# A change to a kernel

A Trainium2 kernel in Tile. Each change is traced through the code before it is run; then its result is given, and at the end why.

## The inputs

From the reference program:

~~~python
D_MODEL = 1024
BATCH = 1
SEQ = 512
DEPTH = 1
DEC_BATCH = 1
DEC_SEQ = 32
PAST_LEN = 512
CHUNK = 64
D_MIX = D_MODEL
RET_WIDTH = D_MIX // 2
RET_HEADS = 4
RET_DK = RET_WIDTH // RET_HEADS
RET_DV = RET_WIDTH // RET_HEADS
RET_ROPE_BASE = 10000.0
ATT_WIDTH = D_MIX - RET_WIDTH
ATT_HEADS = 8
ATT_DH = ATT_WIDTH // ATT_HEADS
ATT_ROT = ATT_DH // 4
IDX_HEADS = 8
IDX_DH = 64
IDX_ROT = IDX_DH // 4
TOPK_MAX = 256
ROPE_THETA = 500000.0
Q_BLOCK = 128
D_FF = 2816
LN_EPS = 1e-5
ALPHA = (2.0 * DEPTH) ** 0.25
BETA = (8.0 * DEPTH) ** -0.25
NEG = -1e30
IN_SIZES = (RET_WIDTH, RET_WIDTH, RET_HEADS * RET_DV, RET_HEADS * RET_DV,
            ATT_WIDTH, ATT_WIDTH, ATT_WIDTH, IDX_HEADS * IDX_DH, IDX_DH, IDX_HEADS)
IN_BETA = (1.0, 1.0, BETA, 1.0, 1.0, 1.0, BETA, 1.0, 1.0, 1.0)
D_IN = sum(IN_SIZES)
kernel_name = "hybrid_retention_dsa_streaming_encoder_step"
F32 = jnp.float32
_drawn_inputs = setup_inputs
def setup_inputs(seed: int = 0) -> dict:
    key = jax.random.key(seed)
    ks = jax.random.split(key, 32)
    nrm = jax.random.normal
    d_in_scale = jnp.asarray(np.concatenate([np.full((s,), b, np.float32) for s, b in zip(IN_SIZES, IN_BETA)]))
    return {
        'x_prompt': nrm(ks[0], (BATCH, SEQ, D_MODEL), F32),
        'x_sample': nrm(ks[1], (DEC_BATCH, DEC_SEQ, D_MODEL), F32),
        'c_prompt': nrm(ks[2], (BATCH, D_MODEL), F32),
        'c_sample': nrm(ks[3], (DEC_BATCH, D_MODEL), F32),
        'cache_k': nrm(ks[4], (DEPTH, DEC_BATCH, PAST_LEN, ATT_HEADS, ATT_DH), F32),
        'cache_v': nrm(ks[5], (DEPTH, DEC_BATCH, PAST_LEN, ATT_HEADS, ATT_DH), F32),
        'cache_idx_k': nrm(ks[6], (DEPTH, DEC_BATCH, PAST_LEN, IDX_DH), F32),
        'state_ret': nrm(ks[7], (DEPTH, DEC_BATCH, RET_HEADS, RET_DK, RET_DV), F32),
        'w_cond': nrm(ks[8], (DEPTH, D_MODEL, 9 * D_MODEL), F32) * (0.1 * D_MODEL ** -0.5),
        'b_cond': nrm(ks[9], (DEPTH, 9 * D_MODEL), F32) * 0.01,
        'ffn1_w_gate': nrm(ks[10], (DEPTH, D_MODEL, D_FF), F32) * D_MODEL ** -0.5,
        'ffn1_w_up': nrm(ks[11], (DEPTH, D_MODEL, D_FF), F32) * D_MODEL ** -0.5,
        'ffn1_w_down': nrm(ks[12], (DEPTH, D_FF, D_MODEL), F32) * (BETA * D_FF ** -0.5),
        'ln1_g': 1.0 + 0.02 * nrm(ks[13], (DEPTH, D_MODEL), F32),
        'ln1_b': 0.02 * nrm(ks[14], (DEPTH, D_MODEL), F32),
        'w_in': nrm(ks[15], (DEPTH, D_MODEL, D_IN), F32) * (D_MODEL ** -0.5) * d_in_scale,
        'w_out': nrm(ks[16], (DEPTH, D_MIX, D_MODEL), F32) * (BETA * D_MIX ** -0.5),
        'ln2_g': 1.0 + 0.02 * nrm(ks[17], (DEPTH, D_MODEL), F32),
        'ln2_b': 0.02 * nrm(ks[18], (DEPTH, D_MODEL), F32),
        'ffn2_w_gate': nrm(ks[19], (DEPTH, D_MODEL, D_FF), F32) * D_MODEL ** -0.5,
        'ffn2_w_up': nrm(ks[20], (DEPTH, D_MODEL, D_FF), F32) * D_MODEL ** -0.5,
        'ffn2_w_down': nrm(ks[21], (DEPTH, D_FF, D_MODEL), F32) * (BETA * D_FF ** -0.5),
        'ln3_g': 1.0 + 0.02 * nrm(ks[22], (DEPTH, D_MODEL), F32),
        'ln3_b': 0.02 * nrm(ks[23], (DEPTH, D_MODEL), F32),
    }
def setup_inputs(seed=0):
    import zlib
    import numpy as np
    out = dict(_drawn_inputs(seed))
    spreads = {}
    factors = {'ln2_g': 2.846, 'ln2_b': 2.875, 'ln3_g': 2.819, 'ln3_b': 2.91}
    for name, (base, spread) in spreads.items():
        noise = np.random.default_rng([zlib.crc32(name.encode()), seed]).standard_normal(out[name].shape)
        drawn = base * np.exp(spread * noise) if base else spread * noise
        out[name] = __import__('jax').numpy.asarray(drawn.astype(out[name].dtype))
    for name, factor in factors.items():
        out[name] = (out[name] * factor).astype(out[name].dtype)
    return out
~~~

## The kernel

This version passes the check below. Parts that the changes do not touch are left out, as marked.

~~~python
import math
from contextlib import ExitStack
import numpy as np
import concourse.bass as bass
import concourse.tile as tile
from concourse import mybir
from concourse._compat import with_exitstack
F32 = mybir.dt.float32
FR = mybir.dt.float32r
I32 = mybir.dt.int32
AF = mybir.ActivationFunctionType
ALU = mybir.AluOpType
NOSYNC = mybir.DependencyInfo(mybir.DependencyClass.NoSync, mybir.DependencyReason.DATA)
P = 128
D = 1024
ND = D // P
TP = 512
TS = 32
T = TP + TS
HT = T // 2
FF = 2816
NF = FF // P
ALPHA = 2.0 ** 0.25
EPS = 1e-5
NEG = -1e30
MARK = -3.4e38
GAM = [1.0 - 2.0 ** (-5.0 - h) for h in range(4)]
HALVES = ((0, HT), (HT, T))
SEGS = ((((0, HT), 0),), (((HT, TP), 0), ((TP, T), 1)))
DOWN_G = ((0, 8), (8, 15), (15, 22))
AHEAD = 3
@with_exitstack
def encoder_layer_kernel(ctx, tc, xT, cT, wc1, w_cond, b_condT, lnp, w_gu1, w_dn1, w_in, w_out, w_gu2, w_dn2,
                         ckT, cv, cikT, s0, cmat, ropes, dec, csm,
                         yT, akT, avT, ikT, st_p, st_s):
    nc = tc.nc
    ctx.enter_context(nc.allow_low_precision("operands are split exactly into two float32r parts"))
    const = ctx.enter_context(tc.tile_pool(name="const", bufs=1))
    up = ctx.enter_context(tc.tile_pool(name="up", bufs=34))
    wr = ctx.enter_context(tc.tile_pool(name="wr", bufs=3))
    wh = ctx.enter_context(tc.tile_pool(name="wh", bufs=4))
    sp = ctx.enter_context(tc.tile_pool(name="sp", bufs=4))
    sm = ctx.enter_context(tc.tile_pool(name="sm", bufs=4))
    pp = ctx.enter_context(tc.tile_pool(name="pp", bufs=4, space=bass.MemoryType.PSUM))
    def unit(name, dt=F32):
        return up.tile([P, 2, T], dt, name=name, tag="u")
    def scr(name, shape=None, dt=F32):
        return sp.tile(shape or [P, T], dt, name=name, tag="s", bufs=3)
    def half_scr(name, shape=None):
        return sp.tile(shape or [P, HT], F32, name=name, tag="t", bufs=4)
    def bank(tag, name):
        return pp.tile([P, 512], F32, name=name, tag=tag, bufs=dict(a=3, l=2, t=2, o=1)[tag])
    last = {}
    def ordered(kind, r):
        if kind in last:
            tc.add_manual_dep(r.ins, last[kind], NOSYNC, reason="order of issue")
        last[kind] = r.ins.name
    def load(*a):
        ordered("load", nc.sync.dma_start(*a))
    def mm(*a, **kw):
        ordered("pe", nc.tensor.matmul(*a, **kw))
    def turned(*a):
        ordered("pe", nc.tensor.transpose(*a))
# ... lines 64 to 66 left out
    def resume(job, base):
        n = next(job, None)
        if n is not None:
            jobs.append((base + n, job))
    def spawn(job):
        resume(job, now[0] + 1)
    def tick():
        now[0] += 1
        due = [j for t, j in jobs if t <= now[0]]
        jobs[:] = [x for x in jobs if x[0] > now[0]]
        for job in due:
            resume(job, now[0])
    c_sb = const.tile([P, ND, 2], F32, name="c_sb")
    load(c_sb, cT)
    cm = const.tile([P, 2 * P + 32], F32, name="cm")
    ident, ones, e0 = cm[:, 0:P], cm[:, P:2 * P], cm[:, 2 * P:]
    bc = const.tile([P, 72], F32, name="bc")
    modT = const.tile([P, 2, 72], F32, name="modT")
    lp = const.tile([P, 6, ND], F32, name="lp")
    cz = const.tile([P, ND, 32], F32, name="cz")
    nc.vector.memset(cz, 0.0)
    ct = const.tile([P, ND, 2], F32, name="ct")
    nc.scalar.activation(ct, c_sb, AF.Tanh, scale=0.5)
    nc.vector.tensor_scalar(ct, ct, 0.5, 0.5, op0=ALU.mult, op1=ALU.add)
    nc.vector.tensor_mul(cz[:, :, 0:2], ct, c_sb)
    def mod(r, m):
        return modT[:, r, 8 * m:8 * m + 8]
    def fetch_w(src, n, name):
        raw = wr.tile([P, ND, P], F32, name=f"wr_{name}", tag="wr")
        load(raw[:, :n, :], src)
        return raw
    def split_w(raw, n, name, lo_eng=None, pool=None, pin=False):
        if pool is None:
            hl = wh.tile([P, 2, ND, P], FR, name=f"wh_{name}", tag="wh")
            hi, lo = hl[:, 0], hl[:, 1]
        else:
            hi, lo = (pool.tile([P, ND, P], FR, name=f"wu_{name}", tag="u") for _ in range(2))
        c = nc.scalar.copy(hi[:, :n, :], raw[:, :n, :])
        if pin:
            tc.keep_in_program_order(c)
        (lo_eng or nc.gpsimd).tensor_tensor(lo[:, :n, :], raw[:, :n, :], hi[:, :n, :].bitcast(F32), op=ALU.subtract)
        return hi, lo
    def mm3(ps, hl, k, act, a, b, start, stop):
        hi, lo = hl
        mm(ps, hi[:, k, :], act[:, 0, a:b], start=start, stop=False)
        mm(ps, hi[:, k, :], act[:, 1, a:b], start=False, stop=False)
        mm(ps, lo[:, k, :], act[:, 0, a:b], start=False, stop=stop)
    stream = []
    split = []
    def ensure(n):
        while len(split) < n and stream:
            src, cnt, kw = stream.pop(0)
            split.append(split_w(fetch_w(src, cnt, "w"), cnt, "w", **kw))
    def next_w():
        ensure(1 + AHEAD)
        return split.pop(0)
    def queue_w(src, n=ND, **kw):
        stream.append((src, n, kw))
    def new_h(name):
        return [unit(f"{name}{d}", FR) for d in range(ND)]
    def k_outer(accs, act, i, step=2):
        a, b = HALVES[i]
        for k in range(ND):
            for hl, ps in accs:
                mm3(ps, hl, k, act[k], a, b, k == 0, k == ND - 1)
            if k % step == step - 1:
                tick()
    def ffn_mm(st, h, which, i):
        hls, banks = st
        if hls[which] is None:
            hls[which] = next_w()
        a, b = HALVES[i]
        ps = bank("a" if which == 0 else "lt"[i], f"gu{which}_{i}")[:, :HT]
        for k in range(ND):
            mm3(ps, hls[which], k, h[k], a, b, k == 0, k == ND - 1)
        banks[which, i] = ps
        tick()
    def ffn_act(st, hid, i):
        a, b = HALVES[i]
        pg, pu = st[1][0, i], st[1][1, i]
        t = half_scr("tnh")
        nc.scalar.activation(t, pg, AF.Tanh, scale=0.5)
        nc.vector.scalar_tensor_tensor(t, t, 1.0, pg, op0=ALU.add, op1=ALU.mult)
        nc.vector.tensor_tensor(t, t, pu, op=ALU.mult)
        nc.scalar.copy(hid[:, 0, a:b], t)
        nc.vector.tensor_tensor(hid[:, 1, a:b], t, hid[:, 0, a:b].bitcast(F32), op=ALU.subtract)
    def ffn_up(h, hid):
        st = [None, None], {}
        for which in range(2):
            for i in range(2):
                ffn_mm(st, h, which, i)
        for i in range(2):
            ffn_act(st, hid, i)
    def xv(xr, d):
        return xr[d // 2][:, d % 2, :]
    def proj_residual(act, xr, coef, order, finish, need=()):
        last = order[-1][2] - 1
        hls, banks, left = {}, {}, {}
        Q = scr("Q", [P, 2, HT])
        S = scr("S", [P, 2, HT])
        def shift(i):
            a, b = HALVES[i]
            Si, Qi = S[:, i], Q[:, i]
            nc.vector.tensor_add(Si, xv(xr, 0)[:, a:b], xv(xr, 1)[:, a:b])
            nc.vector.tensor_add(Si, Si, xv(xr, 2)[:, a:b])
            nc.vector.tensor_add(Si, Si, xv(xr, 3)[:, a:b])
            pr = sp.tile([P, HT], FR, name="shr", tag="t", bufs=4)
            nc.scalar.copy(pr, Si)
            yield 1
            pc = bank("t", "shp")
            mm(pc[:, :HT], onesr, pr, start=True, stop=True)
            c = half_scr("shc")
            nc.scalar.copy(c, pc[:, :HT])
            cb = c.unsqueeze(1).to_broadcast([P, 2, HT])
            for j in range(4):
                nc.vector.tensor_tensor(xr[j][:, :, a:b], xr[j][:, :, a:b], cb, op=ALU.subtract)
            nc.vector.scalar_tensor_tensor(Si, c, -4.0, Si, op0=ALU.mult, op1=ALU.add)
            for d in range(4):
                xe = xv(xr, d)[:, a:b]
                if d == 0:
                    nc.scalar.activation(Qi, xe, AF.Square)
                else:
                    t = half_scr("sq")
                    nc.scalar.activation(t, xe, AF.Square)
                    nc.vector.tensor_add(Qi, Qi, t)
            for d in waiting[i]:
                gather(d, i)
            waiting[i] = None
        waiting = [[], []]
        def gather(d, i):
            a, b = HALVES[i]
            x = xv(xr, d)
            t = half_scr("sq")
            nc.scalar.activation(t, x[:, a:b], AF.Square)
            nc.vector.tensor_add(S[:, i], S[:, i], x[:, a:b])
            nc.vector.tensor_add(Q[:, i], Q[:, i], t)
        for d, k0, k1, i in order:
            if (d, k0) not in hls:
                hl = next_w()
                hls.update({(d, k): (hl, k - k0) for k in range(k0, k1)})
            if (d, i) not in banks:
                banks[d, i] = bank("al"[i], f"dn{i}")
            a, b = HALVES[i]
            while i and not flags.issuperset(need):
                tick()
            ps = banks[d, i]
            for k in range(k0, k1):
                hl, e = hls[d, k]
                mm3(ps[:, :HT], hl, e, act[k], a, b, k == 0, k == last)
            if k1 - 1 < last:
                tick()
                continue
            x = xv(xr, d)
            for (sa, sb), r in SEGS[i]:
                nc.vector.scalar_tensor_tensor(x[:, sa:sb], ps[:, sa - a:sb - a], coef[r][:, d:d + 1], x[:, sa:sb],
                                               op0=ALU.mult, op1=ALU.add)
            if d == 3:
                spawn(shift(i))
            if d > 3:
                if waiting[i] is None:
                    gather(d, i)
                else:
                    waiting[i].append(d)
            if d == 7:
                spawn(finish(i, S, Q))
            tick()
    def ln_half(xr, S, Q, i):
        a, b = HALVES[i]
        pm = bank("t", "pm")
        mm(pm[:, :HT], ones, S[:, i], start=True, stop=True)
        pv = bank("t", "pv")
        mm(pv[:, :HT], ones, Q[:, i], start=True, stop=True)
        v, z = half_scr("lnv"), half_scr("lnz")
        y = sp.tile([P, HT], F32, name="lny", tag="rs", bufs=2)
        nc.scalar.activation(z, pm[:, :HT], AF.Square)
        nc.vector.scalar_tensor_tensor(v, pv[:, :HT], EPS, z, op0=ALU.add, op1=ALU.subtract)
        m = half_scr("lnm")
        nc.scalar.copy(m, pm[:, :HT])
        mean = m.unsqueeze(1).to_broadcast([P, 2, HT])
        for j in range(4):
            eng = nc.vector if j == 3 and i else nc.gpsimd
            eng.tensor_tensor(xr[j][:, :, a:b], xr[j][:, :, a:b], mean, op=ALU.subtract)
        rsqrt(v, y, z)
        return y
    def rsqrt(v, y, z):
        nc.vector.tensor_scalar(z, v.bitcast(I32), -2.0 ** -24, 0.5 * (127.0 - 0.043), op0=ALU.mult, op1=ALU.add)
        nc.scalar.activation(y, z, AF.Exp, scale=math.log(2.0))
        for f in (1.00017, 1.0):
            nc.vector.scalar_tensor_tensor(z, y, -0.5 * f, y, op0=ALU.mult, op1=ALU.mult)
            nc.vector.tensor_tensor(z, z, v, op=ALU.mult)
            nc.vector.scalar_tensor_tensor(y, z, 1.5 * f, y, op0=ALU.add, op1=ALU.mult)
    def ln_to_h(xr, G, B, name, first, gap):
        hn = []
        rs = [None, None]
        def finish(i, S, Q):
            yield 1
            rs[i] = ln_half(xr, S, Q, i)
            if i == 0:
                yield 3
                ensure(4)
                hn.extend(new_h(name))
            a0 = HALVES[i][0]
            for d in range(ND):
                if i == 0 and d == first:
                    yield gap
                x, h = xv(xr, d), hn[d]
                t = half_scr("ht")
                for (a, b), r in SEGS[i]:
                    u = t[:, a - a0:b - a0]
                    nc.vector.scalar_tensor_tensor(u, x[:, a:b], G[r][:, d:d + 1], rs[i][:, a - a0:b - a0],
                                                   op0=ALU.mult, op1=ALU.mult)
                    nc.scalar.activation(h[:, 0, a:b], u, AF.Identity, bias=B[r][:, d:d + 1])
                    nc.vector.scalar_tensor_tensor(h[:, 1, a:b], u, B[r][:, d:d + 1], h[:, 0, a:b].bitcast(F32),
                                                   op0=ALU.add, op1=ALU.subtract)
        return hn, rs, finish
    def residual_next(xr, rs, al, j):
        for i, (a, b) in enumerate(HALVES):
            rb = rs[i].unsqueeze(1).to_broadcast([P, 2, HT])
            tc.keep_in_program_order(nc.gpsimd.tensor_tensor(xr[j][:, :, a:b], xr[j][:, :, a:b], rb, op=ALU.mult))
        for d in (2 * j, 2 * j + 1):
            tc.keep_in_program_order(nc.scalar.activation(xv(xr, d), xv(xr, d), AF.Identity, bias=al[1][:, d:d + 1],
                                                          scale=al[0][:, d:d + 1]))
    def small(name):
        return const.tile([P, ND], F32, name=name)
    def mod_consts(n, msh, msc, lg, lb):
        G, B = [], []
        for r in range(2):
            g, bb = small(f"G{n}{r}"), small(f"B{n}{r}")
            nc.vector.tensor_scalar(g, mod(r, msc), 1.0, None, op0=ALU.add)
            nc.vector.tensor_mul(bb, g, lb)
            nc.vector.tensor_add(bb, bb, mod(r, msh))
            nc.vector.tensor_mul(g, g, lg)
            G.append(g)
            B.append(bb)
        return G, B
    def gate_coef(n, m, c):
        out = []
        for r in range(2):
            g = small(f"C{n}{r}")
            nc.vector.tensor_scalar(g, mod(r, m), c, c, op0=ALU.mult, op1=ALU.add)
            out.append(g)
        return out
    def alpha_ln(n, lg, lb):
        ag, ab = small(f"ag{n}"), small(f"ab{n}")
        nc.vector.tensor_scalar(ag, lg, ALPHA, None, op0=ALU.mult)
        nc.vector.tensor_scalar(ab, lb, ALPHA, None, op0=ALU.mult)
        return ag, ab
    DN = [(d, *g, i) for d in range(6) for g in DOWN_G for i in range(2)]
    DN += [(6, 0, 8, 0), (6, 0, 8, 1), (6, 8, 15, 0), (6, 8, 15, 1), (6, 15, 22, 0)]
    DN += [(7, *g, 0) for g in DOWN_G] + [(6, 15, 18, 1), (6, 18, 22, 1)] + [(7, *g, 1) for g in DOWN_G]
    OUT = [(d, 0, 8, i) for i in range(2) for d in range(ND)]
    def queue_ffn(w_gu, w_dn, f0):
        for f in range(f0, NF):
            for which in range(2):
                queue_w(w_gu[f, which])
        for d in range(ND):
            for k0, k1 in DOWN_G:
                queue_w(w_dn[d][:, k0:k1, :], k1 - k0)
    queue_ffn(w_gu1, w_dn1, 2)
    for c in range(4):
        queue_w(w_in[c], lo_eng=nc.gpsimd if c else nc.vector, pool=up)
    for c in [4] + [17 + hh + 4 * j for hh in range(4) for j in range(3)] + [
            5 + c + 4 * j for c in range(4) for j in range(3)] + [29, 30, 31, 32]:
        queue_w(w_in[c])
    for d in range(ND):
        queue_w(w_out[d], lo_eng=nc.vector if d % 2 else None, pool=up if d > 3 else None)
    for which in range(2):
        queue_w(w_gu2[0, which], pool=up)
    queue_ffn(w_gu2, w_dn2, 1)
    xr = [unit(f"xr{j}") for j in range(4)]
    h = new_h("h1_")
    g1 = const.tile([P, 2, ND], F32, name="g1")
    sts = [([None, None], {}) for _ in range(2)]
    ACC = ((0, 0, 0, "a"), (0, 0, 1, "a"), (0, 1, 0, "a"), (0, 1, 1, "o"), (1, 0, 0, "t"), (1, 0, 1, "t"), (1, 1, 0, "l"))
    done = [0] * len(ACC)
    def catch_up(n, top):
        f, which, i, tag = ACC[n]
        hls, banks = sts[f]
        a, b = HALVES[i]
        if top > done[n] and done[n] == 0:
            banks[which, i] = bank(tag, "gu_e")[:, :HT]
        while done[n] < top:
            k = done[n]
            mm3(banks[which, i], hls[which], k, h[k], a, b, k == 0, k == ND - 1)
            done[n] += 1
    wcs, raws = [], []
    for d in range(ND):
        for q in range(2):
            wcs.append(up.tile([P, 4, 256], F32, name="wc1", tag="u"))
# ... lines 356 to 364 left out
    def pinned(r):
        tc.keep_in_program_order(r)
    def c1_part(pc, d, q):
        w = wcs[2 * d + q]
        for k in range(4):
            for e in range(2):
                j = 2 * (k % 2) + e
                mm(pc[32 * j:32 * j + 32, 0:P], cz[:, 4 * q + k, :], w[:, k, P * e:P * e + P],
                   start=(q == 0 and k < 2), stop=(q == 1 and k > 1), tile_position=(0, 32 * j), skip_group_check=True)
    c1b = bank("l", "c1")
    for d in range(ND):
        pc = c1b[:, 2 * P * (d % 2):2 * P * (d % 2) + 2 * P]
        c1_part(pc, d, 0)
        c1_part(pc, d, 1)
        me = half_scr("me", [P, P])
        pinned(nc.scalar.copy(me, pc[:, 0:P]))
        if d in (0, 1, 2, 7):
            n = min(d, 3)
            sts[n // 2][0][n % 2] = split_w(raws[n], ND, "gu_e", nc.vector if n in (1, 2) else None,
                                            up if n < 2 else None, True)
        for n in range(2, len(ACC)):
            catch_up(n, d - (n // 2 if n < 6 else 8))
        turned(pc[:, P:2 * P], me, ident)
        v = pc[:, P:2 * P].rearrange("p (k e z) -> p k e z", k=2, z=32)
        m = modT[:, :, 0:16].rearrange("p r (e x) -> p e r x", e=2)[:, :, :, d]
        bb = bc[:, 0:16].rearrange("p (e x) -> p e x", e=2)[:, :, d:d + 1].to_broadcast([P, 2, 2])
        nc.vector.tensor_tensor(m, v[:, 0, :, 0:2], bb, op=ALU.add)
        nc.vector.tensor_tensor(m, v[:, 1, :, 0:2], m, op=ALU.add)
        nc.vector.tensor_scalar(g1[:, :, d:d + 1], modT[:, :, 8 + d:9 + d], 1.0, None, op0=ALU.add)
        x = xv(xr, d)
        for i in range(2):
            a0, b0 = HALVES[i]
            f = half_scr("hf")
            for (a, b), r in SEGS[i]:
                nc.vector.tensor_scalar(f[:, a - a0:b - a0], x[:, a:b], g1[:, r, d:d + 1], modT[:, r, d:d + 1],
                                        op0=ALU.mult, op1=ALU.add)
            pinned(nc.scalar.copy(h[d][:, 0, a0:b0], f))
            nc.vector.tensor_tensor(h[d][:, 1, a0:b0], f, h[d][:, 0, a0:b0].bitcast(F32), op=ALU.subtract)
        for n in range(2):
            catch_up(n, d)
    for top in (ND - 1, ND):
        for n in range(len(ACC)):
            catch_up(n, top)
    ensure(AHEAD)
    onesr = const.tile([P, P], FR, name="onesr")
    nc.vector.tensor_scalar(onesr, ones, 2.0, None, op0=ALU.mult)
# ... lines 411 to 428 left out
    def cond():
        for m in range(2, 9):
            acc = [up.tile([P, 1024], F32, name=f"ca{m}_{r}", tag="u") for r in range(2)]
            for d in range(ND):
                w = up.tile([P, 1024], F32, name=f"wc{m}_{d}", tag="u")
                load(w, w_cond[d * P:(d + 1) * P, 1024 * m:1024 * m + 1024])
                for r in range(2):
                    c = cz[:, d, r:r + 1]
                    if d == 0:
                        nc.vector.tensor_scalar(acc[r], w, c, None, op0=ALU.mult)
                    else:
                        nc.vector.scalar_tensor_tensor(acc[r], w, c, acc[r], op0=ALU.mult, op1=ALU.add)
                yield 1 if d % 4 < 3 else 2
            spawn(cond_done(m, acc))
    hid = []
    for f in range(NF):
        hid.append(unit("hid", FR))
        if f < 2:
            if f == 1:
                ffn_mm(sts[1], h, 1, 1)
            for i in range(2):
                ffn_act(sts[f], hid[f], i)
        else:
            ffn_up(h, hid[f])
        if f == 1:
            for j in range(4):
                nc.gpsimd.tensor_scalar(xr[j], xr[j], ALPHA, 0.0, op0=ALU.mult, op1=ALU.add)
            spawn(cond())
    C1 = gate_coef(1, 2, 0.25)
    al1 = alpha_ln(1, lp[:, 0, :], lp[:, 1, :])
    al2 = alpha_ln(2, lp[:, 2, :], lp[:, 3, :])
    G2, B2 = mod_consts(2, 3, 4, lp[:, 0, :], lp[:, 1, :])
    h, rs, fin = ln_to_h(xr, G2, B2, "h2_", 4, 1)
    proj_residual(hid, xr, C1, DN, fin)
    C2 = gate_coef(2, 5, 1.0)
    C3 = gate_coef(3, 8, 0.25)
    G3, B3 = mod_consts(3, 6, 7, lp[:, 2, :], lp[:, 3, :])
    xd = nc.dram_tensor("x_spill", [4, P, 2 * T], F32, kind="Internal").ap()
    def project(evac):
        hl = next_w()
        for i, (a, b) in enumerate(HALVES):
            ps = bank("a", "in")[:, :HT]
            for k in range(ND):
                mm3(ps, hl, k, h[k], a, b, k == 0, k == ND - 1)
            evac(ps, a, b)
            tick()
    SWAP = list(range(32))
    for q_ in range(8):
        SWAP[q_], SWAP[q_ + 8] = q_ + 8, q_
    def taken(name):
        zs = unit(name)
        def evac(ps, a, b):
            nc.scalar.copy(zs[:, 0, a:b], ps)
        return zs, evac
    def rope_start(zs, out):
        z, sw = zs[:, 0, :], zs[:, 1, :]
        nc.vector.stream_shuffle(sw, z, SWAP)
        nc.gpsimd.tensor_mul(sw, sw, tabA[:, 1, :])
        nc.vector.tensor_mul(out, z, tabA[:, 0, :])
    def rope_end(zs, out):
        nc.vector.tensor_add(out, out, zs[:, 1, :])
    def rope_partial(zs, out):
        rope_start(zs, out)
        rope_end(zs, out)
    def project_full(out):
        sw = scr("sw")
        def evac(ps, a, b):
            nc.scalar.copy(sw[0:64, a:b], ps[64:128])
            nc.scalar.copy(sw[64:128, a:b], ps[0:64])
            nc.vector.tensor_mul(out[:, a:b], ps, tabR[:, 0, a:b])
        project(evac)
        nc.gpsimd.tensor_mul(sw, sw, tabR[:, 1, :])
        nc.gpsimd.tensor_add(out, out, sw)
    def other(s):
        return slice(64 - 64 * s, 128 - 64 * s)
    def own(s):
        return slice(64 * s, 64 * s + 64)
    def stack(dst, src, s):
        nc.scalar.copy(dst[own(s)], src[own(s)])
        nc.vector.tensor_tensor(dst[other(s)], src[own(s)], dst[own(s)].bitcast(F32), op=ALU.subtract)
    def spread(hi, lo, src, s):
        nc.scalar.copy(hi[own(s)], src[own(s)])
        nc.scalar.copy(hi[other(s)], src[own(s)])
        nc.gpsimd.tensor_tensor(lo[own(s)], src[own(s)], hi[own(s)].bitcast(F32), op=ALU.subtract)
        nc.vector.tensor_tensor(lo[other(s)], src[own(s)], hi[own(s)].bitcast(F32), op=ALU.subtract)
    hls = [next_w() for c in range(4)]
    misc = unit("misc")
    cs = misc[:, 0, 0:276]
    load(cs, csm)
    gk = cs[:, 0:16]
    gks = cs[:, 16:20]
    gq = cs[:, 20:148]
    sel = cs[:, 148:276]
    iqz = misc[:, 0, 288:544]
    nc.gpsimd.memset(iqz, 0.0)
    cik = misc[:, 1, 0:512]
    load(cik, cikT)
# ... lines 526 to 530 left out
    for i, (a, b) in enumerate(HALVES):
        accs = [(hls[c], bank(("aaao", "lltt")[i][c], "in")[:, :HT]) for c in range(4)]
        k_outer(accs, h, i)
        for c, (_, ps) in enumerate(accs):
# ... lines 535 to 539 left out
    ISC = (8.0 ** -0.5) * (64.0 ** -0.5)
# ... lines 541 to 544 left out
    def head_weights():
        yield 0
        piw = bank("t", "piw")
        for t in range(4):
            turned(piw[:, t * P:(t + 1) * P], z[:, t * P:(t + 1) * P], ident)
        nc.vector.tensor_scalar(iw, piw.rearrange("p (t f) -> p t f", t=4)[:, :, 64:72], ISC, None, op0=ALU.mult)
        piw = bank("t", "piws")
        turned(piw[0:32, 0:P], z[:, TP:T], ident)
        for hh in range(8):
            j = hh % 4
            nc.vector.tensor_scalar(iws[32 * j:32 * j + 32, hh // 4:hh // 4 + 1], piw[0:32, 64 + hh:65 + hh], ISC,
                                    None, op0=ALU.mult)
    spawn(head_weights())
    iq = []
    def index_query(c, zs):
        q = scr("iqf")
        rope_partial(zs, q)
        st = unit("iqs", FR)
        for s in range(2):
            hh = 2 * c + s
            stack(st[:, s, 0:TP], q[:, 0:TP], s)
            nc.gpsimd.tensor_copy(iqz[own(s), 32 * hh:32 * hh + 32], q[own(s), TP:T])
        iq.append(st)
    zs4, ev4 = taken("zs")
    def queries():
        for c in range(4):
            index_query(c, (*zss[1:], zs4)[c])
            yield 1
        spawn(indexer())
# ... lines 574 to 577 left out
    def indexer():
# ... lines 579 to 582 left out
        for t in range(1, 4):
            L = P * (t + 1)
            acc = work[t]
            for hh in range(8):
                ps = bank("o" if hh % 2 else "l", "isc")
                lq = iq[hh // 2][:, hh % 2, t * P:(t + 1) * P]
                mm(ps[:, :L], lq, iks[:, 0, 0:L], start=True, stop=False)
                mm(ps[:, :L], lq, iks[:, 1, 0:L], start=False, stop=True)
                rl = scr("rl")
                nc.scalar.activation(rl[:, :L], ps[:, :L], AF.Relu)
                if hh == 0:
                    nc.vector.tensor_scalar(acc, rl[:, :L], iw[:, t, hh:hh + 1], None, op0=ALU.mult)
                else:
                    nc.vector.scalar_tensor_tensor(acc, rl[:, :L], iw[:, t, hh:hh + 1], acc, op0=ALU.mult,
                                                   op1=ALU.add)
# ... lines 598 to 618 left out
    def topk():
        for t, rate in ((1, 3), (2, 2), (3, 1), ('s', 1)):
# ... lines 621 to 623 left out
            for n in range(17 if t == 's' else 16):
                m8 = sm.tile([P, 8], F32, name="m8", tag="m8")
# ... lines 626 to 630 left out
            if t != 's':
                L = P * (t + 1)
# ... lines 633 to 636 left out
    def spill():
        yield 0
        for j in range(4):
            nc.sync.dma_start(xd[j], xr[j].rearrange("p a t -> p (a t)"))
    spawn(spill())
    def value_chunk(V, vsm, out, flag):
        z = scr("vz")
        def evac(ps, a, b):
            nc.scalar.copy(z[:, a:b], ps)
        def turn():
            yield 1
            pt = bank("t", "vt")
            for t in range(4):
                turned(pt[:, t * P:(t + 1) * P], z[:, t * P:(t + 1) * P], ident)
            nc.scalar.copy(V, pt)
            pt = bank("t", "vts")
            turned(pt[0:32, 0:P], z[:, TP:T], ident)
            nc.vector.tensor_copy(vsm, pt[0:32, 0:P])
            yield 1
            flags.add(flag)
# ... lines 657 to 659 left out
        spawn(turn())
    def wait_for(*need):
        while not flags.issuperset(need):
            yield 1
    load(tabR, ropes[1])
    ret = [unit(f"ret{j}") for j in range(2)]
    def retention(hh):
# ... lines 667 to 678 left out
        sa, sb = unit("rsA"), unit("rsB")
# ... lines 680 to 684 left out
        V = vu[:, 0, 0:512]
# ... lines 686 to 748 left out
    def head_norm(parts):
        n = len(parts)
        stt = sm.tile([P, n, 6], F32, name="bst", tag="bst")
        mv = sm.tile([P, n, 2], F32, name="bmv", tag="bmv")
        w = sm.tile([P, 3, n], F32, name="hnw", tag="hnw")
# ... lines 754 to 762 left out
    def softmax_rows(Pt, mx):
        nm = sm.tile([P, 1], F32, name="nm", tag="nm")
        nc.vector.tensor_scalar(nm, mx, -0.125, None, op0=ALU.mult)
        l = sm.tile([P, 1], F32, name="l", tag="l")
        nc.scalar.activation(Pt, Pt, AF.Exp, bias=nm, scale=0.125, accum_out=l)
        rl = sm.tile([P, 1], F32, name="rl", tag="rl")
        nc.vector.reciprocal(rl, l)
        nc.vector.tensor_scalar(Pt, Pt, rl, None, op0=ALU.mult)
    def masked(Pt, ps, bias, mx):
        nc.vector.tensor_tensor_reduce(out=Pt, in0=ps, in1=bias, scale=1.0, scalar=-3.0e38, op0=ALU.add, op1=ALU.max,
                                       accum_out=mx)
    Vs, stacks = {}, {}
    def pair_inputs(c):
# ... lines 776 to 778 left out
        V = unit("aV")
# ... lines 780 to 782 left out
        def keys(zs):
            rope_start(zs, k)
            yield 1
            rope_end(zs, k)
            nc.sync.dma_start(akT[c], k)
            yield 0
            for s in range(2):
                spread(st[1][:, s, 0:TP], st[2][:, s, 0:TP], k[:, 0:TP], s)
            nc.gpsimd.tensor_copy(kn, k[:, TP:T])
        def queries(zs):
            rope_start(zs, q)
            yield 1
            rope_end(zs, q)
            yield 0
            for s in range(2):
                stack(st[0][:, s, 0:TP], q[:, 0:TP], s)
            for s in range(2):
                nc.gpsimd.tensor_copy(qz[own(s), 32 * s:32 * s + 32], q[own(s), TP:T])
        for job in (keys, queries):
            zs, evac = taken("zs")
# ... lines 803 to 806 left out
        value_chunk(V[:, 0, 0:512], V[0:32, 1, 128:256], avT[c], ("pair", c))
    mixed = {}
    def mixed_part(m, src, a, b):
        nc.scalar.copy(mixed[m][:, 0, a:b], src)
        nc.vector.tensor_tensor(mixed[m][:, 1, a:b], src, mixed[m][:, 0, a:b].bitcast(F32), op=ALU.subtract)
    def sample_attention(g):
        yield from wait_for(("mask", 's'), ("pair", 2 * g + 1), ("att", 2 * g + 1))
        ck = unit("ck")
        load(ck[:, :, 0:512], ckT[2 * g:2 * g + 2].rearrange("c p t -> p c t"))
        cvt = up.tile([P, 4, 256], F32, name="cvt", tag="u")
        load(cvt, cv[g])
        yield 1
        ps, p2 = bank("l", "sl"), bank("l", "sl2")
# ... lines 820 to 828 left out
        mx = sm.tile([P, 2], F32, name="mx2", tag="mx2")
        masked(Pt[:, 0:512], ps, work['s'][:, 0:512], mx[:, 0:1])
        masked(Pt[:, 512:544], p2[:, 0:32], work['s'][:, 512:544], mx[:, 1:2])
        m = sm.tile([P, 1], F32, name="mxs", tag="mx")
# ... lines 833 to 839 left out
        PT = pu[:, 1, 0:512]
        nc.scalar.copy(PT, pt)
        PT2 = half_scr("PsT2", [P, P])
        nc.scalar.copy(PT2[0:32], pt2[0:32, 0:P])
        yield 1
        po = bank("l", "spo")
        for j in range(4):
            hh = 4 * g + j
            pc = po[64 * (j % 2):64 * (j % 2) + 64, 32 * (j // 2):32 * (j // 2) + 32]
            for t in range(4):
                mm(pc, cvt[:, t, 64 * j:64 * j + 64], PT[:, t * P + 32 * j:t * P + 32 * j + 32], start=(t == 0),
                   stop=False, skip_group_check=True)
            v = Vs[hh // 2][0:32, 1, 128 + 64 * (j % 2):192 + 64 * (j % 2)]
            mm(pc, v, PT2[0:32, 32 * j:32 * j + 32], start=False, stop=True, skip_group_check=True)
        for e in range(2):
            mixed_part(4 + 2 * g + e, po[:, 32 * e:32 * e + 32], TP, T)
        flags.add(("sample", g))
    def attention():
        tiles = [(c, t) for c in range(4) for t in range(4)]
        pipe = [None] * 3
        pus, outs = {}, {}
        def logits(c, t):
            L = P * (t + 1)
            qs, kh, kl = stacks[c]
            for s in range(2):
                ps = bank("l", "lg")
                lq = qs[:, s, t * P:(t + 1) * P]
                mm(ps[:, :L], lq, kh[:, s, 0:L], start=True, stop=False)
                mm(ps[:, :L], lq, kl[:, s, 0:L], start=False, stop=True)
                pu = unit("Pu")
                mx = sm.tile([P, 1], F32, name="mx", tag="mx")
# ... lines 871 to 873 left out
        def turn(c, t):
            L = P * (t + 1)
            for s in range(2):
                pu = pus[c, t, s]
                pt = bank("t", "pt")
                for kt in range(t + 1):
                    turned(pt[:, kt * P:(kt + 1) * P], pu[:, 0, kt * P:(kt + 1) * P], ident)
                nc.scalar.copy(pu[:, 1, :L], pt[:, :L])
        def values(c, t):
            if t == 0:
                outs[c] = bank("o", "po")
                mixed[4 + c] = unit("mx", FR)
            po, V = outs[c], Vs[c][:, 0, 0:512]
            for s in range(2):
# ... lines 888 to 897 left out
        while tiles or any(pipe):
            item = None
            if tiles and flags.issuperset([("pair", tiles[0][0]), ("mask", tiles[0][1])]):
                item = tiles.pop(0)
            if pipe[2]:
# ... lines 903 to 916 left out
    def reload():
        for j in range(4):
            load(xr[j].rearrange("p a t -> p (a t)"), xd[j])
        yield 3
        for j in range(4):
            residual_next(xr, rs1, al1, j)
            yield 1
    rs1 = rs
    for hh in range(4):
        mixed[hh] = unit("mx", FR)
        if hh == 0:
            xr = [unit(f"xq{j}") for j in range(4)]
# ... lines 929 to 931 left out
        def gated(ps, a, b):
            t = half_scr("rgt")
            nc.scalar.activation(t, ps, AF.Tanh, scale=0.5)
            nc.vector.scalar_tensor_tensor(t, t, 1.0, ps, op0=ALU.add, op1=ALU.mult)
            nc.vector.tensor_mul(t, t, rt[:, a:b])
            mixed_part(hh, t, a, b)
        project(gated)
    while ("att0", 3) not in flags:
        tick()
    h, rs, fin = ln_to_h(xr, G3, B3, "h3_", 3, 4)
    proj_residual(mixed, xr, C2, OUT, fin, [("sample", 1)])
    hid = [unit("hid", FR), unit("hid", FR)]
    sts = [([next_w(), next_w()], {}) for f in range(2)]
    for i in range(2):
        for f in range(2):
            for which in range(2):
                sts[f][1][which, i] = bank(("aaao", "lltt")[i][2 * f + which], "gu_e")[:, :HT]
        k_outer([(sts[f][0][w], sts[f][1][w, i]) for f in range(2) for w in range(2)], h, i)
        for f in range(2):
            ffn_act(sts[f], hid[f], i)
    def residual():
        yield 2
        for j in range(4):
            residual_next(xr, rs, al2, j)
            yield 1
    spawn(residual())
    for f in range(2, NF):
        hid.append(unit("hid", FR))
        ffn_up(h, hid[f])
    def finish_out(i, S, Q):
        a, b = HALVES[i]
        if i == 0:
            yield 1
        y = ln_half(xr, S, Q, i)
        yb = y.unsqueeze(1).to_broadcast([P, 2, HT])
        xs = [xr[j][:, :, a:b] for j in range(4)]
        for j in range(4):
            (nc.gpsimd if j == 3 else nc.vector).tensor_tensor(xs[j], xs[j], yb, op=ALU.mult)
        for d in range(ND):
            x = xs[d // 2][:, d % 2]
            g, bb = lp[:, 4, d:d + 1], lp[:, 5, d:d + 1]
            if d in ((5, 7), (3, 5, 7))[i]:
                r = nc.vector.tensor_scalar(x, x, g, bb, op0=ALU.mult, op1=ALU.add)
            else:
                r = nc.scalar.activation(x, x, AF.Identity, bias=bb, scale=g)
            tc.keep_in_program_order(r)
            if d < 2:
                nc.sync.dma_start(yT[d][:, a:b], x)
            elif d % 2:
                nc.sync.dma_start(yT[d - 1:d + 1].rearrange("d p t -> p d t")[:, :, a:b], xs[d // 2])
    proj_residual(hid, xr, C3, DN, finish_out)
    while jobs:
        tick()
_OUTS = [((ND, P, T), "float32"), ((4, P, T), "float32"), ((4, P, T), "float32"), ((64, T), "float32"),
         ((4, P, P), "float32"), ((4, P, P), "float32")]
def _rope_tables():
    f = np.float32
    pos = np.arange(T, dtype=f)
    out = np.zeros((2, P, 2, T), f)
    def cs(rot, base):
        inv = (f(1.0) / (f(base) ** (np.arange(0, rot, 2, dtype=f) / f(rot)))).astype(f)
        ang = pos[:, None] * inv[None, :]
        return np.cos(ang).T, np.sin(ang).T
    c, s = cs(16, 500000.0)
    out[0, :, 0, :] = 1.0
    for r0 in (0, 64):
        out[0, r0:r0 + 8, 0], out[0, r0 + 8:r0 + 16, 0] = c, c
        out[0, r0:r0 + 8, 1], out[0, r0 + 8:r0 + 16, 1] = -s, s
    c, s = cs(128, 10000.0)
    out[1, 0:64, 0], out[1, 64:128, 0] = c, c
    out[1, 0:64, 1], out[1, 64:128, 1] = -s, s
    return out
def _consts():
    m = np.arange(P)
# ... lines 1006 to 1014 left out
    for h in range(4):
# ... lines 1016 to 1018 left out
        csm[:, 20 + 32 * h:52 + 32 * h] = g[h] ** (np.arange(32)[None, :] + 1)
    return cmat, dec.astype(np.float32), csm.astype(np.float32)
def _in_columns():
    r = np.arange
    ik, iw = r(4096, 4160), r(4160, 4168)
    cols = [np.concatenate([ik, iw, ik[:56]])]
    for base in (3584, 2560, 2048, 3072, 0, 512, 1024, 1536):
        cols += [r(base + P * c, base + P * c + P) for c in range(4)]
    return cols
def kernel(x_prompt, x_sample, c_prompt, c_sample, cache_k, cache_v, cache_idx_k, state_ret,
           w_cond, b_cond, ffn1_w_gate, ffn1_w_up, ffn1_w_down, ln1_g, ln1_b, w_in, w_out, ln2_g, ln2_b,
           ffn2_w_gate, ffn2_w_up, ffn2_w_down, ln3_g, ln3_b):
    import concourse.bacc as _bacc
    from concourse.bass_utils import run_bass_kernel_spmd as _run
    A = np.asarray
    cmat, dec, csm = _consts()
    def blocks(w):
        w = A(w)
        k, n = w.shape[0] // P, w.shape[1] // P
        return w.reshape(k, P, n, P).transpose(2, 1, 0, 3)
    def gate_up(g, u):
        return np.stack([blocks(g[0]), blocks(u[0])], axis=1)
    win, wc = A(w_in)[0], A(w_cond)[0]
    ins = {
# ... lines 1043 to 1051 left out
        "w_out": blocks(A(w_out)[0]),
        "w_gu2": gate_up(A(ffn2_w_gate), A(ffn2_w_up)),
        "w_dn2": blocks(A(ffn2_w_down)[0]),
        "ckT": A(cache_k)[0, 0].reshape(512, 512).T.reshape(4, P, 512),
        "cv": A(cache_v)[0, 0].reshape(4, P, 2, 256).transpose(2, 1, 0, 3),
        "cikT": np.concatenate([A(cache_idx_k)[0, 0].T] * 2, 0),
        "s0": A(state_ret)[0, 0],
        "cmat": cmat, "ropes": _rope_tables(), "dec": dec, "csm": csm,
    }
    nc = _bacc.Bacc("TRN2", target_bir_lowering=False, num_devices=1)
    arrays, args = {}, []
    for name, a in ins.items():
        a = np.ascontiguousarray(a)
        arrays[f"in_{name}"] = a
        args.append(nc.dram_tensor(f"in_{name}", a.shape, mybir.dt.from_np(a.dtype), kind="ExternalInput").ap())
    for i, (shape, dtype) in enumerate(_OUTS):
        args.append(nc.dram_tensor(f"out_{i}", shape, mybir.dt.from_np(np.dtype(dtype)), kind="ExternalOutput").ap())
    with tile.TileContext(nc) as tc:
        encoder_layer_kernel(tc, *args)
# ... lines 1071 to 1076 left out
    c = np.ascontiguousarray
    return (c(y[:TP][None]), c(y[TP:][None]), c(k[:, :, :TP]), c(v[:, :, :TP]), c(ik[:, :, :TP]),
            c(sp_[None, None]), c(k[:, :, TP:]), c(v[:, :, TP:]), c(ik[:, :, TP:]), c(ss_[None, None]))
~~~

## The check

Each version is built for the chip and then run in the instruction-level simulator with its race detector on. The run must end, and the outputs must be finite and agree with the reference within bounds. A version can fail by a data race, a semaphore race, a deadlock, NaN or inf, wrong values, a read of memory that it has not written, or a refusal by the build. The simulator fills memory that was never written with NaN and refuses most reads of bytes that still belong to an earlier tile. Tile gives a tile its slot at its first write; tiles of one tag take their slots in the order in which the code first writes them, while other ready work may be reordered; a deadlock over slots is found when the kernel is built.

## Change 1, to the kernel above

~~~diff
--- before.py
+++ after.py
@@ -38,7 +38,7 @@
     const = ctx.enter_context(tc.tile_pool(name="const", bufs=1))
     up = ctx.enter_context(tc.tile_pool(name="up", bufs=34))
     wr = ctx.enter_context(tc.tile_pool(name="wr", bufs=3))
-    wh = ctx.enter_context(tc.tile_pool(name="wh", bufs=4))
+    wh = ctx.enter_context(tc.tile_pool(name="wh", bufs=5))
     sp = ctx.enter_context(tc.tile_pool(name="sp", bufs=4))
     sm = ctx.enter_context(tc.tile_pool(name="sm", bufs=4))
     pp = ctx.enter_context(tc.tile_pool(name="pp", bufs=4, space=bass.MemoryType.PSUM))
@@ -117,8 +117,8 @@
         while len(split) < n and stream:
             src, cnt, kw = stream.pop(0)
             split.append(split_w(fetch_w(src, cnt, "w"), cnt, "w", **kw))
-    def next_w():
-        ensure(1 + AHEAD)
+    def next_w(ahead=AHEAD):
+        ensure(1 + ahead)
         return split.pop(0)
     def queue_w(src, n=ND, **kw):
         stream.append((src, n, kw))
@@ -159,7 +159,7 @@
             ffn_act(st, hid, i)
     def xv(xr, d):
         return xr[d // 2][:, d % 2, :]
-    def proj_residual(act, xr, coef, order, finish, need=()):
+    def proj_residual(act, xr, coef, order, finish, need=(), ahead={}):
         last = order[-1][2] - 1
         hls, banks, left = {}, {}, {}
         Q = scr("Q", [P, 2, HT])
@@ -202,7 +202,7 @@
             nc.vector.tensor_add(Q[:, i], Q[:, i], t)
         for d, k0, k1, i in order:
             if (d, k0) not in hls:
-                hl = next_w()
+                hl = next_w(ahead.get((d, k0), AHEAD))
                 hls.update({(d, k): (hl, k - k0) for k in range(k0, k1)})
             if (d, i) not in banks:
                 banks[d, i] = bank("al"[i], f"dn{i}")
@@ -217,9 +217,10 @@
                 tick()
                 continue
             x = xv(xr, d)
-            for (sa, sb), r in SEGS[i]:
-                nc.vector.scalar_tensor_tensor(x[:, sa:sb], ps[:, sa - a:sb - a], coef[r][:, d:d + 1], x[:, sa:sb],
-                                               op0=ALU.mult, op1=ALU.add)
+            with tc.high_priority():
+                for (sa, sb), r in SEGS[i]:
+                    nc.vector.scalar_tensor_tensor(x[:, sa:sb], ps[:, sa - a:sb - a], coef[r][:, d:d + 1],
+                                                   x[:, sa:sb], op0=ALU.mult, op1=ALU.add)
             if d == 3:
                 spawn(shift(i))
             if d > 3:
@@ -236,18 +237,27 @@
         mm(pm[:, :HT], ones, S[:, i], start=True, stop=True)
         pv = bank("t", "pv")
         mm(pv[:, :HT], ones, Q[:, i], start=True, stop=True)
-        v, z = half_scr("lnv"), half_scr("lnz")
+        z = half_scr("lnz")
         y = sp.tile([P, HT], F32, name="lny", tag="rs", bufs=2)
         nc.scalar.activation(z, pm[:, :HT], AF.Square)
-        nc.vector.scalar_tensor_tensor(v, pv[:, :HT], EPS, z, op0=ALU.add, op1=ALU.subtract)
         m = half_scr("lnm")
         nc.scalar.copy(m, pm[:, :HT])
-        mean = m.unsqueeze(1).to_broadcast([P, 2, HT])
-        for j in range(4):
-            eng = nc.vector if j == 3 and i else nc.gpsimd
-            eng.tensor_tensor(xr[j][:, :, a:b], xr[j][:, :, a:b], mean, op=ALU.subtract)
-        rsqrt(v, y, z)
-        return y
+        def centre(j, mean=m):
+            x = xr[j][:, :, a:b]
+            nc.vector.tensor_tensor(x, x, mean[:, :HT].unsqueeze(1).to_broadcast([P, 2, HT]), op=ALU.subtract)
+        q = 0.375 + 35.0 / 128.0 * 9e-4
+        v = pv[:, :HT]
+        nc.vector.scalar_tensor_tensor(v, v, EPS, z, op0=ALU.add, op1=ALU.subtract)
+        nc.vector.tensor_scalar(z, v.bitcast(I32), -2.0 ** -24, 0.5 * (127.0 - 0.043), op0=ALU.mult, op1=ALU.add)
+        nc.scalar.activation(y, z, AF.Exp, scale=math.log(2.0))
+        centre(0, pm)
+        nc.vector.scalar_tensor_tensor(v, y, -1.0, v, op0=ALU.mult, op1=ALU.mult)
+        nc.vector.tensor_tensor(v, v, y, op=ALU.mult)
+        nc.vector.scalar_tensor_tensor(z, v, 3.0 + 3.2 * q, v, op0=ALU.add, op1=ALU.mult)
+        nc.vector.scalar_tensor_tensor(v, z, 4.6 + 6.4 * q, v, op0=ALU.add, op1=ALU.mult)
+        nc.scalar.mul(y, y, 0.3125)
+        nc.vector.scalar_tensor_tensor(y, v, 5.8 + 3.2 * q, y, op0=ALU.add, op1=ALU.mult)
+        return y, centre
     def rsqrt(v, y, z):
         nc.vector.tensor_scalar(z, v.bitcast(I32), -2.0 ** -24, 0.5 * (127.0 - 0.043), op0=ALU.mult, op1=ALU.add)
         nc.scalar.activation(y, z, AF.Exp, scale=math.log(2.0))
@@ -260,15 +270,16 @@
         rs = [None, None]
         def finish(i, S, Q):
             yield 1
-            rs[i] = ln_half(xr, S, Q, i)
+            rs[i], centre = ln_half(xr, S, Q, i)
             if i == 0:
                 yield 3
-                ensure(4)
                 hn.extend(new_h(name))
             a0 = HALVES[i][0]
             for d in range(ND):
                 if i == 0 and d == first:
                     yield gap
+                if d % 2 == 0 and d:
+                    centre(d // 2)
                 x, h = xv(xr, d), hn[d]
                 t = half_scr("ht")
                 for (a, b), r in SEGS[i]:
@@ -312,8 +323,8 @@
         nc.vector.tensor_scalar(ab, lb, ALPHA, None, op0=ALU.mult)
         return ag, ab
     DN = [(d, *g, i) for d in range(6) for g in DOWN_G for i in range(2)]
-    DN += [(6, 0, 8, 0), (6, 0, 8, 1), (6, 8, 15, 0), (6, 8, 15, 1), (6, 15, 22, 0)]
-    DN += [(7, *g, 0) for g in DOWN_G] + [(6, 15, 18, 1), (6, 18, 22, 1)] + [(7, *g, 1) for g in DOWN_G]
+    DN += [(6, 0, 8, 0), (6, 0, 8, 1), (6, 8, 15, 0), (6, 15, 22, 0)] + [(7, *g, 0) for g in DOWN_G]
+    DN += [(6, *g, 1) for g in ((8, 12), (12, 15), (15, 18), (18, 22))] + [(7, *g, 1) for g in DOWN_G]
     OUT = [(d, 0, 8, i) for i in range(2) for d in range(ND)]
     def queue_ffn(w_gu, w_dn, f0):
         for f in range(f0, NF):
@@ -332,7 +343,9 @@
         queue_w(w_out[d], lo_eng=nc.vector if d % 2 else None, pool=up if d > 3 else None)
     for which in range(2):
         queue_w(w_gu2[0, which], pool=up)
-    queue_ffn(w_gu2, w_dn2, 1)
+    queue_w(w_gu2[1, 0])
+    queue_w(w_gu2[1, 1], pool=up)
+    queue_ffn(w_gu2, w_dn2, 2)
     xr = [unit(f"xr{j}") for j in range(4)]
     h = new_h("h1_")
     g1 = const.tile([P, 2, ND], F32, name="g1")
@@ -459,7 +472,7 @@
     al2 = alpha_ln(2, lp[:, 2, :], lp[:, 3, :])
     G2, B2 = mod_consts(2, 3, 4, lp[:, 0, :], lp[:, 1, :])
     h, rs, fin = ln_to_h(xr, G2, B2, "h2_", 4, 1)
-    proj_residual(hid, xr, C1, DN, fin)
+    proj_residual(hid, xr, C1, DN, fin, ahead={(6, 15): 7, (7, 0): 6, (7, 8): 5, (7, 15): 4})
     C2 = gate_coef(2, 5, 1.0)
     C3 = gate_coef(3, 8, 0.25)
     G3, B3 = mod_consts(3, 6, 7, lp[:, 2, :], lp[:, 3, :])
@@ -511,7 +524,7 @@
         nc.scalar.copy(hi[other(s)], src[own(s)])
         nc.gpsimd.tensor_tensor(lo[own(s)], src[own(s)], hi[own(s)].bitcast(F32), op=ALU.subtract)
         nc.vector.tensor_tensor(lo[other(s)], src[own(s)], hi[own(s)].bitcast(F32), op=ALU.subtract)
-    hls = [next_w() for c in range(4)]
+    hls = [next_w(0) for c in range(4)]
     misc = unit("misc")
     cs = misc[:, 0, 0:276]
     load(cs, csm)
@@ -939,9 +952,9 @@
     while ("att0", 3) not in flags:
         tick()
     h, rs, fin = ln_to_h(xr, G3, B3, "h3_", 3, 4)
-    proj_residual(mixed, xr, C2, OUT, fin, [("sample", 1)])
+    proj_residual(mixed, xr, C2, OUT, fin, [("sample", 1)], ahead={(d, 0): min(5, 11 - d) for d in range(ND)})
     hid = [unit("hid", FR), unit("hid", FR)]
-    sts = [([next_w(), next_w()], {}) for f in range(2)]
+    sts = [([next_w(0), next_w(0)], {}) for f in range(2)]
     for i in range(2):
         for f in range(2):
             for which in range(2):
@@ -962,11 +975,13 @@
         a, b = HALVES[i]
         if i == 0:
             yield 1
-        y = ln_half(xr, S, Q, i)
+        y, centre = ln_half(xr, S, Q, i)
         yb = y.unsqueeze(1).to_broadcast([P, 2, HT])
         xs = [xr[j][:, :, a:b] for j in range(4)]
         for j in range(4):
-            (nc.gpsimd if j == 3 else nc.vector).tensor_tensor(xs[j], xs[j], yb, op=ALU.mult)
+            if j:
+                centre(j)
+            nc.vector.tensor_tensor(xs[j], xs[j], yb, op=ALU.mult)
         for d in range(ND):
             x = xs[d // 2][:, d % 2]
             g, bb = lp[:, 4, d:d + 1], lp[:, 5, d:d + 1]
@@ -1058,7 +1073,7 @@
         "s0": A(state_ret)[0, 0],
         "cmat": cmat, "ropes": _rope_tables(), "dec": dec, "csm": csm,
     }
-    nc = _bacc.Bacc("TRN2", target_bir_lowering=False, num_devices=1)
+    nc = _bacc.Bacc("TRN2", target_bir_lowering=False, num_devices=1, dynamic_dma_scratch_size=1024)
     arrays, args = {}, []
     for name, a in ins.items():
         a = np.ascontiguousarray(a)
~~~

### Trace

1. The hunks, in order.
 - `wh` goes from 4 to 5 slots.
 - `next_w` takes `ahead`.
 - `proj_residual` takes a dictionary `ahead`, keyed by (d, k0).
 - The residual `scalar_tensor_tensor` is placed in `tc.high_priority()`.
 - `ln_half` is rewritten. `v` is now the PSUM bank `pv`, rsqrt is a cubic correction, and subtraction of the mean moves into `centre`.
 - `ln_to_h` drops `ensure(4)` and calls `centre(d // 2)`.
 - `DN` is reordered at its end.
 - `w_gu2[1, 1]` moves to `up`.
 - The first projection, the w_in prologue, the OUT projection and the FFN2 prologue get new lookahead.
 - `finish_out` calls `centre` and multiplies on VectorE only.
 - `dynamic_dma_scratch_size=1024` is passed to the builder.

2. Space. A `wh` slot is 2·8·128·4 = 8192 B. Printed pools after the change, the small tiles of `sm` aside: `up` 34·4352 = 147968, `wr` 12288, `wh` 40960, `s` 6528, `t` 4352, `rs` 2176; together 214272. Visible constants add about 4.5 KB. The old sum was 8192 lower and fitted under about 208 KiB (224 KiB less 16 KiB scratch). If the scratch is 1024 B per partition, the limit rises by 15360 B, more than the growth. The printed DMAs are all on `nc.sync`, and the Trainium skill's SBUF page ties that scratch to software descriptors. Space closes.

3. Does the new `DN` tail still find its weights? `hls.update({(d, k): (hl, k - k0) ...})` stores every k, so (6, 12), (6, 15) and (6, 18) are present when half 1 arrives. Half 0 of d = 6 covers 0..8, 8..15, 15..22. Half 1 covers 0..8, 8..12, 12..15, 15..18, 18..22. Each k is met once, start at k = 0 and stop at 21. Complete.

4. Are five `wh` slots enough there? When d = 7 half 0 runs, (6,8), (6,15), (7,0), (7,8) and (7,15) are live: exactly 5. (7,15) takes the slot of (6,0), whose last matmul (6,0,8,1) comes earlier. At (6,15), `ensure(8)` yields these four tiles plus w_in 0..3, which have `pool=up`. At (7,0), (7,8), (7,15) the lists already hold 7, 6 and 5, so nothing is fetched. Four remain for `next_w(0)`. No cycle.

5. The `u` slots then: xr 4, hid 22 and the eight w_in tiles make 34, the latter in the slots of h1, dead after the last `ffn_up`. The h2 tiles wait for hid 0..7, released by (7,0,8,1). Those matmuls need `wh` tiles already assigned and a bank `l` freed by a residual that takes no new `t` or `u` slot. The waiting h2 writes do not hold them up.

6. OUT lookahead. d = 0 asks for 6, d = 6 for 6, d = 7 for 5. After d = 7 the four gate/up tiles remain, matching four `next_w(0)`. w_out 0..3 stay live in `wh` through both halves and gu(1,0) is the fifth. In `u`: xr 4, mixed 8, w_out 8, gate/up 6, h3 8: 34. While the sample attention is pending, its ck, cvt and work tiles compete with these. The exact total rests partly on omitted lines of `sample_attention`, `attention` and `pair_inputs`; nothing printed shows more than 34 being needed.

7. The polynomial. Let w = -v·y² = -(1+e). The code forms w³ + (3+3.2q)w² + (4.6+6.4q)w + 5.8 + 3.2q, times 0.3125. At w = -1: -1 + 3 + 3.2q - 4.6 - 6.4q + 5.8 + 3.2q = 3.2, giving 1. The coefficient of e is -1.6·0.3125 = -0.5; of e² it is q; of e³ it is -5/16. That is the series of rsqrt. The seed's e is about 0.03, so the remainder is small. The arithmetic as written is right.

8. `centre` coverage. `centre(0, pm)` runs inside `ln_half`; `ln_to_h` adds 1, 2, 3 before d = 2, 4, 6, and `finish_out` adds 1..3. Each xr half is centred once, before its scaling. `centre(0, pm)` reads x from SBUF and pm from PSUM, one PSUM tensor input, legal. `m` stays alive as a `t` tile until `centre(3)`; during it, `ht` has the remaining `t` slots to use.

9. Operand legality of the chain now that `v = pv[:, :HT]` is PSUM.
 - `v = (v + EPS) - z`: v PSUM, z SBUF. Legal, 4-byte write.
 - `tensor_scalar(z, v.bitcast(I32), ...)`: one PSUM input.
 - `(v, y, -1.0, v)` and `(v, v, y)`: y is in `rs`, SBUF. One PSUM input each.
 - `nc.vector.scalar_tensor_tensor(z, v, 3.0 + 3.2 * q, v, op0=ALU.add, op1=ALU.mult)`: in0 is v and in1 is v, both PSUM.
 - `(v, z, ..., v)`: z is SBUF, one PSUM input.
 - `(y, v, ..., y)`: one.

10. Does any line close the fifth instruction? The Trainium skill's PSUM page says a VectorE instruction may take at most one tensor input from PSUM, and that trn2 reads the second as zeros without an error. The exception covers pointer scalars and the match pairs; 3.0 + 3.2q is an immediate and v is a full [P, 272] tensor, so neither applies. Both operands being the same bank does not reduce the number of tensor inputs. The old code kept `v` in `half_scr("lnv")`, SBUF, so it had no such pair; `ffn_act` likewise folds pg into t before multiplying by pu.

11. Its consequence if it were executed by that rule: z = 0, so v becomes about -(4.6+6.4q) = -7.0 and the last bracket is about 5.8 + 1.2 - 7.0, near 0 rather than 3.2. y would be almost zero, finite but wrong, in all three norms. If a rule check meets the instruction first, the build refuses it.

12. Remaining places. `finish_out` on VectorE only uses SBUF operands. `high_priority` alters scheduling, while the tracked dependencies on x and ps remain. pm and pv are separate banks of tag `t` with 2 slots; pm's last reader is `centre(0, pm)`, so later users of `t` wait but have no part in it.

13. Forecast: the certain fault is the two PSUM tensor inputs in `ln_half`, an operand pairing the hardware does not allow on every schedule. A refusal by the build is the likeliest first sign; wrong values follow if the rule is modelled only in execution, and a pass remains if it is not enforced at all. The possible `u` shortage in OUT ranks below.

Verdict before the run: the build refuses it (chance of passing: 27 in 100).

### Result

The version was refused by the build.

~~~text
AssertionError: scalar_tensor_tensor: in0 and in1 cannot both be in PSUM; an instruction reads at most one non-scalar input from PSUM (copy one to SBUF first)
  line 78, in tick: resume(job, now[0])
  line 68, in resume: n = next(job, None)
  line 273, in finish: rs[i], centre = ln_half(xr, S, Q, i)
  line 256, in ln_half: nc.vector.scalar_tensor_tensor(z, v, 3.0 + 3.2 * q, v, op0=ALU.add, op1=ALU.mult)
~~~

## Trying a fix

Steps 9 and 10 found this fault. The assertion names in0 and in1 of the `scalar_tensor_tensor` at line 256 in `ln_half`: both are `v`, a slice of bank `pv`. A repair must hold w in SBUF; `z` is free once the Exp has read it, so no tile is added.

~~~diff
--- before.py
+++ after.py
@@ -253,7 +253,7 @@
         centre(0, pm)
         nc.vector.scalar_tensor_tensor(v, y, -1.0, v, op0=ALU.mult, op1=ALU.mult)
-        nc.vector.tensor_tensor(v, v, y, op=ALU.mult)
-        nc.vector.scalar_tensor_tensor(z, v, 3.0 + 3.2 * q, v, op0=ALU.add, op1=ALU.mult)
-        nc.vector.scalar_tensor_tensor(v, z, 4.6 + 6.4 * q, v, op0=ALU.add, op1=ALU.mult)
+        nc.vector.tensor_tensor(z, v, y, op=ALU.mult)
+        nc.vector.scalar_tensor_tensor(v, z, 3.0 + 3.2 * q, z, op0=ALU.add, op1=ALU.mult)
+        nc.vector.scalar_tensor_tensor(v, v, 4.6 + 6.4 * q, z, op0=ALU.add, op1=ALU.mult)
         nc.scalar.mul(y, y, 0.3125)
         nc.vector.scalar_tensor_tensor(y, v, 5.8 + 3.2 * q, y, op0=ALU.add, op1=ALU.mult)
~~~

With w in `z`, the three patched instructions read one, zero and one PSUM tensors, and the last still forms (v + 5.8 + 3.2q)·y, so the polynomial is unchanged. Pools and slot counts stay as they were. The build stopped at the first `finish`, so a shortage of `u` slots in the OUT projection, or of `t` slots while `m` lives until `centre(3)`, could still show. Both counts appear to close, so a pass is likelier. Chance of passing: 82 in 100.

The patched version passed the check.

The run confirms that the refusal is gone and that the outputs agree in the simulator; the patched version was not run on a chip. No run tested the change's other hunks alone. The patch cures the fault for the check and gives up no part of the change.

"A repair must hold w in SBUF" is too strong: forming `v + 3.0 + 3.2 * q` in `z`, then multiplying by `v`, would also do.

## Why change 1 failed

A VectorE instruction takes at most one tensor input from PSUM. The Trainium skill's PSUM page gives this limit, and the builder enforces it as an assertion while the code is traced.

Before the change, `v` was the SBUF tile `half_scr("lnv")`. `pv` was read once, beside `z`, and `rsqrt` worked on SBUF tiles alone, so no pairing of its operands could break the limit.

On a chip. The build refuses this version, so no program exists and nothing reaches a chip.

The trace in hindsight. The forecast was right, and by the true cause. Steps 9 and 10 decided it: the first lists the operands one instruction at a time, the second finds no exception that applies.

Step 7 is false in "That is the series of rsqrt": the coefficient of e² is q = 0.375 + 35.0 / 128.0 * 9e-4, about 0.375246, while the series has 0.375. The coefficients themselves recount as written, and so do the byte sums of step 2 and the slot counts of steps 4 and 5.

The refusal settles the doubt in step 13 about enforcement. Step 6's slot total rested partly on omitted lines; the patched version keeps those hunks and passes the check, so no shortage of slots stopped its build.

To carry over. When a change turns an SBUF scratch into a view of a PSUM bank, list in0 and in1 of every VectorE instruction that uses it. One tensor given as both inputs is still two PSUM inputs.
